# A change to a kernel

A Trainium2 kernel in Tile. Each change is traced through the code before it is run; then its result is given, and at the end why.

## The inputs

From the reference program:

~~~python
D_MODEL = 1024
BATCH = 1
SEQ = 1024
DEPTH = 4
GRID_W = 64
CTX_LEN = 256
N_MIXERS = 3
HEAD_DIM = 64
MIX_WIDTH = D_MODEL
A_HEADS = 16
A_KV_HEADS = 4
A_GROUP = A_HEADS // A_KV_HEADS
A_IN = A_HEADS * HEAD_DIM + 2 * A_KV_HEADS * HEAD_DIM + MIX_WIDTH
B_HEADS = MIX_WIDTH // HEAD_DIM
WIN_H = 8
WIN_W = 16
B_IN = 3 * B_HEADS * HEAD_DIM + MIX_WIDTH
C_HEADS = MIX_WIDTH // (2 * HEAD_DIM)
C_V_DIM = 2 * HEAD_DIM
C_IN = 2 * C_HEADS * 2 * HEAD_DIM + C_HEADS * C_V_DIM + MIX_WIDTH
N_A = (DEPTH + 2) // 3
N_B = (DEPTH + 1) // 3
N_C = DEPTH // 3
Q_BLOCK = 128
QB_ROWS = Q_BLOCK // GRID_W
ROPE_BASE = 10000.0
EPS = 1e-6
NEG_INF = -1e30
kernel_name = "hybrid_dit_interleaved_gqa_na_diff"
_drawn_inputs = setup_inputs
def setup_inputs(seed: int = 0) -> dict:
    key = jax.random.key(seed)
    ks = jax.random.split(key, 28)
    f32 = jnp.float32
    def nrm(k, shape, scale):
        return jax.random.normal(k, shape, f32) * scale
    def gain(k, shape):
        return 1.0 + 0.02 * jax.random.normal(k, shape, f32)
    d_in = D_MODEL ** -0.5
    d_mix = MIX_WIDTH ** -0.5
    return {
        "x": nrm(ks[0], (BATCH, SEQ, D_MODEL), 1.0),
        "c": nrm(ks[1], (BATCH, D_MODEL), 1.0),
        "ctx": nrm(ks[2], (BATCH, CTX_LEN, D_MODEL), 1.0),
        "c_ctx": nrm(ks[3], (D_MODEL,), 1.0),
        "norm_g": gain(ks[4], (DEPTH, D_MODEL)),
        "ada_w": nrm(ks[5], (DEPTH, D_MODEL, 3 * D_MODEL), 0.5 * d_in),
        "ada_b": nrm(ks[6], (DEPTH, 3 * D_MODEL), 0.01),
        "a_w_in": nrm(ks[7], (N_A, D_MODEL, A_IN), d_in),
        "a_q_g": gain(ks[8], (N_A, HEAD_DIM)),
        "a_k_g": gain(ks[9], (N_A, HEAD_DIM)),
        "a_w_out": nrm(ks[10], (N_A, MIX_WIDTH, D_MODEL), d_mix),
        "b_w_in": nrm(ks[11], (N_B, D_MODEL, B_IN), d_in),
        "b_q_g": gain(ks[12], (N_B, HEAD_DIM)),
        "b_k_g": gain(ks[13], (N_B, HEAD_DIM)),
        "b_rpb": nrm(ks[14], (N_B, B_HEADS, 2 * WIN_H - 1, 2 * WIN_W - 1), 0.1),
        "b_w_out": nrm(ks[15], (N_B, MIX_WIDTH, D_MODEL), d_mix),
        "c_w_in": nrm(ks[16], (N_C, D_MODEL, C_IN), d_in),
        "c_q_g": gain(ks[17], (N_C, HEAD_DIM)),
        "c_k_g": gain(ks[18], (N_C, HEAD_DIM)),
        "c_lam_q1": nrm(ks[19], (N_C, HEAD_DIM), 0.1),
        "c_lam_k1": nrm(ks[20], (N_C, HEAD_DIM), 0.1),
        "c_lam_q2": nrm(ks[21], (N_C, HEAD_DIM), 0.1),
        "c_lam_k2": nrm(ks[22], (N_C, HEAD_DIM), 0.1),
        "c_subln_g": gain(ks[23], (N_C, C_V_DIM)),
        "c_w_out": nrm(ks[24], (N_C, MIX_WIDTH, D_MODEL), d_mix),
    }
def setup_inputs(seed=0):
    import zlib
    import numpy as np
    out = dict(_drawn_inputs(seed))
    spreads = {}
    factors = {'norm_g': 8.0,
     'ada_b': 7.758,
     'a_q_g': 8.0,
     'a_k_g': 8.0,
     'b_q_g': 8.0,
     'b_k_g': 8.0,
     'b_rpb': 8.0,
     'c_q_g': 8.0,
     'c_k_g': 8.0,
     'c_lam_q1': 8.0,
     'c_lam_k1': 8.0,
     'c_lam_q2': 8.0,
     'c_lam_k2': 8.0,
     'c_subln_g': 8.0}
    for name, (base, spread) in spreads.items():
        noise = np.random.default_rng([zlib.crc32(name.encode()), seed]).standard_normal(out[name].shape)
        drawn = base * np.exp(spread * noise) if base else spread * noise
        out[name] = __import__('jax').numpy.asarray(drawn.astype(out[name].dtype))
    for name, factor in factors.items():
        out[name] = (out[name] * factor).astype(out[name].dtype)
    return out
~~~

## The kernel

This version passes the check below. Parts that the changes do not touch are left out, as marked.

~~~python
import math
from contextlib import ExitStack
import numpy as np
import concourse.bass as bass
import concourse.tile as tile
from concourse import mybir
from concourse.masks import make_identity
from concourse._compat import with_exitstack
F32 = mybir.dt.float32
F32R = mybir.dt.float32r
BF16 = mybir.dt.bfloat16
AF = mybir.ActivationFunctionType
ALU = mybir.AluOpType
AX = mybir.AxisListType
PSUM = bass.MemoryType.PSUM
DRAM = bass.MemoryType.DRAM
P = 128
D = 1024
KT = D // P
SEQ = 1024
CTX = 256
TOK = SEQ + CTX
HD = 64
GRID_W = 64
ROWS = SEQ // GRID_W
WIN_H, WIN_W = 8, 16
DEPTH = 4
EPS = 1e-6
ROPE_BASE = 10000.0
GROUPS = ((0, 4), (4, 4), (8, 2))
RPAD = 136
RLEN = 768
COLS = ((0, 24), (8, 32), (24, 32), (40, 24))
TSPAN = 480
def shape_constants():
# ... lines 36 to 43 left out
    rope = np.stack([np.tile(cos, (1, 4)), np.tile(sin, (1, 4))]).astype(np.float32)
    row, col = t // GRID_W, t % GRID_W
    cs = np.clip(col - WIN_W // 2, 0, GRID_W - WIN_W)
    rs = np.clip(row - WIN_H // 2, 0, ROWS - WIN_H)
    nc_, nr_ = GRID_W - WIN_W + 1, ROWS - WIN_H + 1
    sel = np.zeros((nc_ + nr_, SEQ), np.float32)
    pen = np.full((nc_ + nr_ + 1, TOK), -1e30, np.float32)
    for i in range(nc_):
        sel[i] = cs == i
# ... lines 53 to 59 left out
    sel = np.stack([sel, sel[:, order]])
    pen = np.stack([pen, np.concatenate([pen[:, order], pen[:, SEQ:]], 1)])
# ... lines 62 to 68 left out
def hl(scr):
    return [(scr, 0, False), (scr, 1, False)]
NSEL = (GRID_W - WIN_W + 1) + (ROWS - WIN_H + 1)
class Net:
    def __init__(self, ctx, tc, ins, out, depth):
        self.tc, self.nc, self.ins, self.out, self.depth = tc, tc.nc, ins, out, depth
        nc = self.nc
        self.sb = ctx.enter_context(tc.tile_pool(name="sb", bufs=1))
        self.ps = ctx.enter_context(tc.tile_pool(name="ps", bufs=1, space=PSUM))
        self.dr = ctx.enter_context(tc.tile_pool(name="dr", bufs=1, space=DRAM))
        self.n = 0
        self.consts()
    WHOLES, HALVES = 42, 12
    def uid(self, s):
        self.n += 1
        return f"{s}_{self.n}"
    def slot(self, shape, dt=F32, name="g"):
        w = int(np.prod(shape[1:]))
        assert w <= 1024
        if w <= 512:
            t = self.sb.tile([P, 512], dt, tag="h", name=self.uid(name), bufs=self.HALVES)
        else:
            t = self.sb.tile([P, 1024], dt, tag="g", name=self.uid(name), bufs=self.WHOLES)
        t = t[: shape[0], :w]
        if len(shape) == 3:
            t = t.rearrange("p (a b) -> p a b", b=shape[2])
        elif len(shape) == 4:
            t = t.rearrange("p (a b c) -> p a b c", b=shape[2], c=shape[3])
        return t
    def small(self, shape, tag, bufs, dt=F32):
        return self.sb.tile(shape, dt, tag=tag, name=self.uid(tag), bufs=bufs)
    def pa(self, name="pa"):
        return self.ps.tile([P, 1024], F32, tag="pa", name=self.uid(name), bufs=3)
    def pb(self, name="pb"):
        return self.ps.tile([P, 512], F32, tag="pb", name=self.uid(name), bufs=2)
    def dram(self, shape, dt=F32, name="d"):
        n = self.uid(name)
        return self.dr.tile(shape, dt, tag=n, name=n, bufs=1)
    def dma(self, out, in_):
        if out.dtype == F32R:
            out = out.bitcast(F32)
        if in_.dtype == F32R:
            in_ = in_.bitcast(F32)
        self.nc.sync.dma_start(out, in_)
    def round_act(self, out, in_, scale=1.0):
        self.nc.scalar.activation(out, in_, AF.Copy, scale=scale)
    def round_pool(self, out, in_):
        self.nc.gpsimd.tensor_scalar(out=out, in0=in_, scalar1=1.0, scalar2=0.0, op0=ALU.mult, op1=ALU.add)
    def sub(self, out, a, b):
        self.nc.vector.tensor_tensor(out, a, b, op=ALU.subtract)
    def rsqrt(self, ss, n, scale, extra=None):
        nc = self.nc
        r = self.small([P, 16], "rstd", 6)[:, :n]
        if extra is None:
            nc.gpsimd.tensor_scalar(out=r, in0=ss, scalar1=scale, scalar2=EPS, op0=ALU.mult, op1=ALU.add)
        else:
            nc.gpsimd.tensor_tensor(extra, extra, extra, op=ALU.mult)
            nc.gpsimd.tensor_scalar(out=extra, in0=extra, scalar1=EPS, scalar2=0.0, op0=ALU.mult, op1=ALU.add)
            nc.gpsimd.tensor_scalar(out=r, in0=ss, scalar1=scale, scalar2=0.0, op0=ALU.mult, op1=ALU.add)
            nc.gpsimd.tensor_tensor(r, r, extra, op=ALU.add)
        nc.gpsimd.tensor_tensor(r, r, self.mhalf[:, :n], op=ALU.pow)
        return r
    def consts(self):
        nc, sb, ins = self.nc, self.sb, self.ins
        c = lambda shape, name, dt=F32: sb.tile(shape, dt, tag=name, name=name, bufs=1)
# ... lines 134 to 159 left out
    def ada_steps(self, l, parts=(0, 1, 2)):
        nc, ins = self.nc, self.ins
# ... lines 162 to 165 left out
        st = {}
        def load(part, k):
            w = self.slot([P, D], name="adaw")
            self.dma(w, ins["ada_w"][l, k * P : (k + 1) * P, part * D : (part + 1) * D])
            st[part, k] = w
        def mult(part, ks):
            if ks[0] == 0:
                st["acc"] = self.pa("ada")
            for h in range(2):
                for k in ks:
# ... lines 176 to 183 left out
                    )
        def rows(part):
            st["rows"] = self.slot([P, D], name="adar")
            nc.scalar.activation(st["rows"], st["acc"], AF.Copy)
            self.dma(st["rows"][2:3], ins["ada_b"][l : l + 1, part * D : (part + 1) * D])
# ... lines 189 to 222 left out
            def step(i=i):
                if i < len(todo):
                    for k in range(4):
                        load(todo[i][0], todo[i][1] * 4 + k)
                if i:
                    p, h = todo[i - 1]
                    mult(p, [h * 4 + k for k in range(4)])
# ... lines 230 to 235 left out
    def new_h(self):
        self.h = {}
    def norm_rows(self, xn, x):
        nc = self.nc
        junk = self.small([P, D], "junk", 1, BF16)
        ss = self.small([P, 16], "ss", 4)[:, :1]
        nc.scalar.activation(junk, x, AF.Square, accum_out=ss)
        nc.vector.tensor_scalar_mul(xn, x, self.rsqrt(ss, 1, 1.0 / D))
    def transposed(self, xn):
        pt = self.pa("xT")
        for k in range(KT):
            self.nc.tensor.transpose(pt[:, k * P : (k + 1) * P], xn[:, k * P : (k + 1) * P], self.ident)
        return pt.rearrange("p (k c) -> p k c", c=P)
# ... lines 249 to 278 left out
    def h_op(self, which, t, k):
        o = (t % 2) * P
        return self.h[t // 2, k // 4][which][:, k % 4, o : o + P]
    def weight_steps(self, w, c0, width):
        n = 1024 // width
        parts = []
        def step(a):
            raw = self.slot([P, n, width], name="wraw")
            self.dma(raw, w[a * n * P : (a + 1) * n * P, c0 : c0 + width].rearrange("(k p) c -> p k c", p=P))
            hi = self.slot([P, n, width], F32R, "whi")
            lo = self.slot([P, n, width], F32R, "wlo")
            self.round_pool(hi, raw)
            self.sub(lo, raw, hi)
            parts.append((hi, lo))
        return (lambda which, k: parts[k // n][which][:, k % n, :]), [lambda a=a: step(a) for a in range(KT // n)]
    def weights(self, w, c0, width):
        f, steps = self.weight_steps(w, c0, width)
        for x in steps:
            x()
        return f
    PROD = ((0, 0), (0, 1), (1, 0))
# ... lines 300 to 302 left out
        ps = self.pa("proj").rearrange("p (t c) -> p t c", c=256)[:, :n, :]
# ... lines 304 to 318 left out
        ps = self.proj_tokens(wop, g).rearrange("p t (h d) -> p (t h) d", d=HD)
# ... lines 320 to 325 left out
        nc.vector.tensor_tensor(y, ps, rstd.unsqueeze(2).to_broadcast([P, m, HD]), op=ALU.mult)
# ... lines 327 to 355 left out
        hi = self.slot([P, 2, n * P], F32R, "qkhi")
        lo = self.slot([P, 2, n * P], F32R, "qklo")
# ... lines 358 to 379 left out
    def proj_v(self, wop, g, scr):
        t0, n = g
        ps = self.proj_tokens(wop, g)
        v = self.slot([P, n, 256], name="v")
        self.nc.scalar.activation(v, ps, AF.Copy)
        self.dma(scr[t0 * P : (t0 + n) * P, :].rearrange("(t p) c -> p t c", p=P), v)
    def proj_z_tokens(self, wop, g, scr, gain):
        t0, n = g
        ps = self.proj_tokens(wop, g)
        z = self.slot([P, n, 256], name="z")
        self.nc.scalar.activation(z, ps, AF.Silu)
        z3 = z.rearrange("p t (h d) -> p (t h) d", d=P)
        self.nc.gpsimd.tensor_tensor(z3, z3, gain.unsqueeze(1).to_broadcast([P, n * 2, P]), op=ALU.mult)
        self.dma(scr[t0 * P : (t0 + n) * P, :].rearrange("(t p) c -> p t c", p=P), z)
# ... lines 394 to 396 left out
        ps = self.pa("zT")
# ... lines 398 to 411 left out
    def run_blocks(self, w, blocks, lag=2):
        late = []
        nxt = self.first_w
        for i, (c0, steps) in enumerate(blocks):
            wop = nxt
            if i + 1 < len(blocks):
                nxt = self.weights(w, blocks[i + 1][0], 256)
            for f, args in steps:
                late.append(f(wop, *args()) if callable(args) else f(wop, *args))
                if len(late) > lag:
                    g = late.pop(0)
                    if g is not None:
                        g()
        for g in late:
            if g is not None:
                g()
    class Heads:
        def __init__(self, net, name, parts=2, w=TOK, swap=False):
            self.t = net.dram([4, parts, HD, w], F32R, name)
            self.parts, self.w, self.swap = parts, w, swap
        def ap(self, off, ap):
            return bass.AP(tensor=self.t.tensor, offset=self.t.offset + off, ap=ap)
        def at(self, i, part):
            if self.parts == 1:
                part = 0
            elif self.swap:
                part = 1 - part
            return (i * self.parts + part) * HD * self.w
        def write(self, part, b, t0, n):
            w = self.w
            return self.ap(self.at(2 * b, part) + t0, [[self.parts * HD * w, 2], [w, HD], [1, n]])
        def one(self, i, part, t0, n, heads=1):
            w = self.w
            ap = [[w, HD], [1, n]]
            if heads > 1:
                ap.insert(1, [self.parts * HD * w, heads])
            return self.ap(self.at(i, part) + t0, ap)
        def both(self, i, t0, n, heads=1):
            w = self.w
            ap = [[w, 2 * HD], [1, n]]
            if heads > 1:
                ap.insert(1, [2 * HD * w, heads])
            return self.ap(i * 2 * HD * w + t0, ap)
        def twice(self, i, part, t0, n):
            return self.ap(self.at(i, part) + t0, [[0, 2], [self.w, HD], [1, n]])
    def load_k(self, scr, i, n):
        nc = self.nc
        kc = self.slot([P, 2, n, CTX], F32R, "kc")
        self.dma(kc[:, 0], scr.both(i, SEQ, CTX, heads=n))
        self.dma(kc[0:HD, 1], scr.one(i, 0, SEQ, CTX, heads=n))
        nc.gpsimd.memset(kc[HD : HD + 1, 1].bitcast(F32), 1.0)
        out = []
        for h in range(n):
            k1 = self.slot([P, SEQ], F32R, "k1")
            k2 = self.slot([HD + 1, SEQ], F32R, "k2")
            self.dma(k1, scr.both(i + h, 0, SEQ))
            self.dma(k2[0:HD], scr.one(i + h, 0, 0, SEQ))
            nc.gpsimd.memset(k2[HD : HD + 1].bitcast(F32), 1.0)
            out.append(((k1, k2), kc[:, :, h, :]))
        return out
    @staticmethod
    def k_op(K, which, kt):
        lat, kc = K
        if kt < 8:
            return lat[which][:, kt * P : (kt + 1) * P]
        return kc[:, which, (kt - 8) * P : (kt - 7) * P]
    def load_q(self, scr, heads, t0, n):
        q1 = self.slot([P, 2, n], F32R, "q1")
        q2 = self.slot([HD + 1, 2, n], F32R, "q2")
        for hh, i in enumerate(heads):
            self.dma(q1[:, hh, :], scr.twice(i, 0, t0, n))
        self.dma(q2[0:HD], scr.one(heads[0], 1, t0, n, heads=2))
        return q1, q2
    def max_rows(self, M, n, dst, wide=False):
        nc = self.nc
        mm = self.small([P, 32], "mm", 2)[:, :n]
        nc.vector.tensor_reduce(out=mm, in_=M, axis=AX.X, op=ALU.max)
        pt = self.pa("mT") if wide else self.pb("mT")
        nc.tensor.transpose(pt[:n, :P], mm, self.ident)
        mr = self.small([32, P], "mr", 2, F32R)
        nc.scalar.activation(mr[:n], pt[:n, :P], AF.Copy, scale=-1.0)
        for d, lo, hi in dst:
            self.dma(d, mr[lo:hi])
    def split_out(self, og, scr, pair, t0, n):
        hi = self.slot([P, n], F32R, "oghi")
        lo = self.slot([P, n], F32R, "oglo")
        self.round_pool(hi, og)
        self.sub(lo, og, hi)
        for d, src in zip(scr, (hi, lo)):
            self.dma(d[:, pair, :n], src)
    def inverse(self, s, n):
        nc = self.nc
        r = self.slot([P, n], name="r0")
        nc.scalar.activation(r, s, AF.Ln)
        nc.scalar.activation(r, r, AF.Exp, scale=-1.0)
        nc.gpsimd.tensor_tensor(s, s, r, op=ALU.mult)
        nc.vector.scalar_tensor_tensor(out=r, in0=s, scalar=-2.0, in1=r, op0=ALU.add, op1=ALU.mult)
        return r
    class Unit:
        pass
    def softmax_unit(self, qscr, heads, Ks, vsrc, zscr, ogscr, pair, t0, n, kts, finish):
# ... lines 513 to 516 left out
        st = {}
        def load():
            st["q"] = self.load_q(qscr, heads, t0, n)
            st["K"] = Ks()
            st["M"] = self.small([P, 8, 2], "M", 2)
            st["v"] = vsrc()
        def max_lat(hh, qt):
            q1 = st["q"][0]
            ps = self.pa("sl")
            k1 = st["K"][hh][0][0]
            for c in range(2):
                nc.tensor.matmul(
                    ps[:, c * 512 : c * 512 + 512],
                    q1[:, hh, qt * P : (qt + 1) * P],
                    k1[:, c * 512 : c * 512 + 512],
                    start=True,
                    stop=True,
                )
            nc.vector.tensor_reduce(out=st["M"][:, hh * nq + qt, 0:1], in_=ps, axis=AX.X, op=ALU.max)
        def max_ctx(hh):
            q1 = st["q"][0]
            ps = self.pa("sc").rearrange("p (q k) -> p q k", k=CTX)
            kc = st["K"][hh][1]
            for qt in range(nq):
                nc.tensor.matmul(ps[:, qt, :], q1[:, hh, qt * P : (qt + 1) * P], kc[:, 0, :], start=True, stop=True)
            o = st["M"][:, hh * nq : (hh + 1) * nq, 1 if lat else 0]
            nc.vector.tensor_reduce(out=o, in_=ps[:, :nq, :], axis=AX.X, op=ALU.max)
        def rows():
            q2 = st["q"][1]
            d = q2[HD : HD + 1].rearrange("o h q -> o (h q)")
            self.max_rows(st["M"][:, : 2 * nq, : 2 if lat else 1], 2 * nq, [(d, 0, 2 * nq)])
        def scores(j, kt):
# ... lines 549 to 553 left out
            for hh in range(2):
                K = st["K"][hh]
# ... lines 556 to 562 left out
        u.load, u.rows = load, rows
        u.maxima = [lambda h=h, q=q: max_lat(h, q) for h in range(2) for q in range(nq)] if lat else []
        u.maxima += [lambda h=h: max_ctx(h) for h in range(2)]
        u.body, u.end = finish(st, scores, kts, n, nq, pair, t0, zscr, ogscr)
        return u
    def finish_chunk(self, o, accs, n, t0, zscr, ogscr, pair, wide=False):
        nc = self.nc
        sp = (self.pa("sum") if wide else self.pb("sum"))[:, :n]
        for a, acc in enumerate(accs):
            for hh in range(2):
                nc.tensor.matmul(
                    sp[hh * HD : (hh + 1) * HD, :],
                    self.ones[:, :HD],
                    acc[:, hh, :],
                    start=a == 0,
                    stop=a == len(accs) - 1,
                    tile_position=(0, hh * HD),
                )
        s = self.slot([P, n], name="s")
        nc.scalar.activation(s, sp, AF.Copy)
        z = self.slot([P, n], name="zl")
        self.dma(z, zscr[:, pair % 2, t0 : t0 + n])
        og = self.slot([P, n], name="og")
        nc.vector.tensor_tensor(og, o, z, op=ALU.mult)
        r = self.inverse(s, n)
        nc.vector.scalar_tensor_tensor(out=og, in0=og, scalar=-1.0, in1=r, op0=ALU.mult, op1=ALU.mult)
        self.split_out(og, ogscr, pair, t0, n)
    def finish_plain(self, st, scores, kts, n, nq, pair, t0, zscr, ogscr):
        nc = self.nc
        N = len(kts)
# ... lines 593 to 612 left out
        def body(j, kt):
            scores(j, kt)
            if j > 0:
                pv(j - 1, kts[j - 1])
            if j == N - 1:
                pv(j, kt)
        def end():
            accs = [st["acc", s] for s in range(2) if ("acc", s) in st]
            self.finish_chunk(st["o"], accs, n, t0, zscr, ogscr, pair)
        return [lambda j=j, kt=kt: body(j, kt) for j, kt in enumerate(kts)], end
    LEAD = 5
    def run_units(self, units, extra=()):
        pre = self.nc.scalar.preload_act_table_set("natural_log_exp_and_others")
        self.tc.keep_in_program_order(pre)
        ev = []
        t, prev = 0.0, 8.0
        for u in units:
            n = len(u.body)
            first = t - self.LEAD - prev
            ev.append((first - 6, u.load))
            if hasattr(u, "load2"):
                ev.append((t - self.LEAD - 2, u.load2))
            for i, m in enumerate(u.maxima):
                ev.append((first + prev * (i + 0.5) / len(u.maxima), m))
            ev.append((t - self.LEAD, u.rows))
            for i, b in enumerate(u.body):
                ev.append((t + i, b))
            ev.append((t + n + 0.5, u.end))
            t, prev = t + n, n
        for lo, hi, steps in extra:
            for i, x in enumerate(steps):
                ev.append((t * (lo + (hi - lo) * (i + 0.5) / len(steps)), x))
        for _, f in sorted(ev, key=lambda e: e[0]):
            f()
    def out_proj(self, l, wop, og, tiles):
# ... lines 648 to 650 left out
        self.new_h()
        new = {t: self.out[t * P : (t + 1) * P, :] if last else self.dram([P, D], name="xres") for t in tiles}
        def load(h, t):
            s = 0 if t < 8 else 1
            cs = slice(h * 512, h * 512 + 512)
            c, o = (t // 4, (t % 4) * P) if t < 8 else (2, (t - 8) * P)
            ot = []
            for w_ in range(2):
                a = self.slot([P, 8, P], F32R, "ogt")
                self.dma(a, og[c][w_][:, :, o : o + P])
                ot.append(a)
            if s not in gts:
                gts[s] = self.slot([P, D], name="gt")
                self.dma(gts[s], self.gate[l][s])
            if h == 0 or last:
                full = x = self.slot([P, 512], name="xo")
            else:
                full = self.slot([P, D], name="xo")
                self.dma(full[:, :512], new[t][:, :512])
                x = full[:, cs]
            self.dma(x, self.xres[t][:, cs])
            return ot, full, x
# ... lines 673 to 703 left out
    def first_block(self, l):
        kind, j = l % 3, l // 3
        return (self.ins[("a_w_in", "b_w_in", "c_w_in")[kind]][j], 1024, 256)
# ... lines 707 to 709 left out
        self.dma(gb, bass.AP(tensor=g.tensor, offset=g.offset, ap=[[0, P], [1, HD]]))
# ... lines 711 to 728 left out
    def layer_a(self, l, j, need_ctx, extra):
        ins = self.ins
# ... lines 731 to 739 left out
        def q_args(b, g):
            if not qtab:
                qtab.append(self.rope_tables(qg))
            return (g, hl(qscr[b])) + qtab[0]
        blocks = [(1024, [(self.proj_qk, (g, hl(kscr)) + ktab) for g in GROUPS])]
        blocks.append((1280, [(self.proj_v, (g, vscr)) for g in GROUPS]))
# ... lines 746 to 754 left out
        def vload():
            if not vt:
                for t0, n in GROUPS:
                    s = self.slot([P, n, 256], name="vl")
                    self.dma(s, vscr[t0 * P : (t0 + n) * P, :].rearrange("(t p) c -> p t c", p=P))
                    vt.append(s)
        cache = {}
        units = []
        def kget(g):
            if g not in cache:
                cache[g] = self.load_k(kscr, g, 1)
            return cache[g] * 2
        for g in range(4):
            def vsrc(g=g):
                vload()
                return lambda hh, kt: vt[kt // 4][:, kt % 4, g * HD : (g + 1) * HD]
            todo = [(c * 512, 512, list(range(10)), pr, og[c]) for c in range(2) for pr in range(2)]
            if need_ctx:
                todo += [(SEQ, CTX, [8, 9], pr, og[2]) for pr in range(2)]
            for t0, n, kts, pr, o in todo:
                units.append(
# ... lines 776 to 782 left out
    def bias_tables(self, rpb):
        nc = self.nc
        nh = rpb.shape[0]
        fwd = self.slot([nh, RLEN], name="rpbf")
        nc.vector.memset(fwd, 0.0)
        self.dma(
            fwd[:, RPAD : RPAD + 480].rearrange("h (r c) -> h r c", c=32)[:, :, 0:31], rpb
        )
        nc.vector.tensor_scalar_mul(fwd, fwd, HD**0.5)
        rev = self.slot([nh, RLEN], name="rpbr")
        nc.vector.tensor_copy(rev, fwd[:, ::-1])
        out = []
        for a in (fwd, rev):
            d = self.dram([nh, RLEN], name="rpb")
            self.dma(d, a)
            out.append(d)
        return out
    def load_bias(self, dst, tabs, h, i):
        d = tabs[1 - i]
        o = (RLEN - RPAD - 32 * 3 - 7 - TSPAN, RPAD + 32 * 10 + 23 + 1 - TSPAN)[i]
        self.dma(
            dst, bass.AP(tensor=d.tensor, offset=d.offset + h * RLEN + o, ap=[[32, 8], [1, 16], [1, TSPAN]])
        )
    MROW = HD + NSEL
    def unit_b(self, q, k, i0, tabs, h0, vsrc, zscr, ogs, pair, need_ctx):
        nc = self.nc
        u = self.Unit()
        st = {}
        R = self.MROW
        SC = HD**-0.5
        grid = lambda a: a.rearrange("p (r c) -> p r c", c=GRID_W)
        NM = 20 if need_ctx else 16
        def load():
            for hh in range(2):
                q2t = self.slot([R, SEQ], F32R, "q2t")
                self.dma(q2t[0:HD], q["t"].one(i0 + hh, 0, 0, SEQ))
                self.dma(q2t[HD:R], self.sel[1])
                k2n = self.slot([R, SEQ], F32R, "k2n")
                self.dma(k2n[0:HD], k["n"].one(i0 + hh, 0, 0, SEQ))
                self.dma(k2n[HD:R], self.pen[0, :NSEL, :SEQ])
                st["max", hh] = (q2t, k2n)
            c = self.slot([P, 4, CTX], F32R, "kc")
            self.dma(c[:, 0:2, :], k["t"].both(i0, SEQ, CTX, heads=2))
            self.dma(c[0:HD, 2:4, :], k["t"].one(i0, 0, SEQ, CTX, heads=2))
            for hh in range(2):
                self.dma(c[HD : R + 1, 2 + hh, :], self.pen[0, :, SEQ:])
            st["c"] = c
            st["T"] = []
            for i in range(2):
                T = self.slot([P, 2, TSPAN], name="bias")
                for hh in range(2):
                    self.load_bias(T[:, hh, :], tabs, h0 + hh, i)
                st["T"].append(T.rearrange("p h (r c) -> p h r c", c=32)[:, :, ::-1, ::-1])
            if need_ctx:
                qc = self.slot([P, 4, CTX], F32R, "qc")
                self.dma(qc[:, 0:2, :], q["n"].both(i0, SEQ, CTX, heads=2))
                self.dma(qc[0:HD, 2:4, :], q["n"].one(i0, 0, SEQ, CTX, heads=2))
                for hh in range(2):
                    self.dma(qc[HD:R, 2 + hh, :], self.sel[0, :, :CTX])
                st["qc"] = qc
            st["M"] = self.small([P, 20, 2], "Mb", 2)
        def load2():
            for hh in range(2):
                q1 = self.slot([P, SEQ], F32R, "q1")
                self.dma(q1, q["n"].both(i0 + hh, 0, SEQ))
                q2 = self.slot([R + 1, SEQ], F32R, "q2")
                self.dma(q2[0:HD], q["n"].one(i0 + hh, 0, 0, SEQ))
                self.dma(q2[HD:R], self.sel[0])
                k1 = self.slot([P, SEQ], F32R, "k1")
                self.dma(k1, k["t"].both(i0 + hh, 0, SEQ))
                k2 = self.slot([R + 1, SEQ], F32R, "k2")
                self.dma(k2[0:HD], k["t"].one(i0 + hh, 0, 0, SEQ))
                self.dma(k2[HD : R + 1], self.pen[1, :, :SEQ])
                st["h", hh] = (q1, q2, k1, k2)
            st["v"] = vsrc()
        def max_lat(j, half):
            r0, nr = (0, 11) if half == 0 else (4, 12)
            c0, ncol = COLS[j]
            qt = half * 4 + j
            n = nr * ncol
            ps = self.pa("sl").rearrange("p (h n) -> p h n", h=2)
            for hh in range(2):
                q2t, k2n = st["max", hh]
                nc.tensor.matmul(
                    ps[:, hh, :n],
                    q2t[:, qt * P : (qt + 1) * P],
                    grid(k2n)[:, r0 : r0 + nr, c0 : c0 + ncol],
                    start=True,
                    stop=True,
                )
            for hh in range(2):
                T = st["T"][0][:, hh, r0 - half * 8 + 4 :, c0 - j * 16 + 8 :][:, :nr, :ncol]
                junk = self.small([P, 384], "sj", 2)[:, :n].rearrange("p (r c) -> p r c", c=ncol)
                nc.vector.tensor_tensor_reduce(
                    out=junk, in0=ps[:, hh, :n].rearrange("p (r c) -> p r c", c=ncol), in1=T, scale=1.0,
                    scalar=-3e38, op0=ALU.add, op1=ALU.max, accum_out=st["M"][:, hh * 8 + j * 2 + half, 0:1],
                )
        def max_ctx(hh, half):
            ps = self.pa("sc").rearrange("p (q k) -> p q k", k=CTX)
            for j in range(2):
                for a in range(2):
                    qt = a * 4 + half * 2 + j
                    nc.tensor.matmul(
                        ps[:, j * 2 + a, :], st["max", hh][0][:, qt * P : (qt + 1) * P], st["c"][0:R, 2 + hh, :],
                        start=True, stop=True,
                    )
            o = st["M"][:, hh * 8 + half * 4 : hh * 8 + half * 4 + 4, 1]
            nc.vector.tensor_reduce(out=o, in_=ps, axis=AX.X, op=ALU.max)
        def max_cq():
            ps = self.pa("sc").rearrange("p (q k) -> p q k", k=CTX)
            for hh in range(2):
                for i in range(2):
                    nc.tensor.matmul(
                        ps[:, hh * 2 + i, :], st["qc"][0:R, 2 + hh, i * P : (i + 1) * P], st["c"][0:R, 2 + hh, :],
                        start=True, stop=True,
                    )
            nc.vector.tensor_reduce(out=st["M"][:, 16:20, 0], in_=ps, axis=AX.X, op=ALU.max)
            nc.vector.tensor_copy(st["M"][:, 16:20, 1], st["M"][:, 16:20, 0])
        def rows():
            dst = []
            for hh in range(2):
                q2 = grid(st["h", hh][1][R : R + 1])
                for j in range(4):
                    i = hh * 8 + j * 2
                    dst.append((q2[:, :, j * 16 : j * 16 + 16], i, i + 2))
            if need_ctx:
                dst.append((st["qc"][R : R + 1, 2:4, :].rearrange("o h q -> o (h q)"), 16, 20))
            self.max_rows(st["M"][:, :NM, :], NM, dst, wide=True)
        def cq(kt):
            ps = self.pa("st").rearrange("p (h q) -> p h q", q=CTX)
            ks = slice(kt * P, (kt + 1) * P)
            for hh in range(2):
                nc.tensor.matmul(ps[:, hh, :], st["c"][:, hh, ks], st["qc"][:, hh, :], start=True, stop=False)
                nc.tensor.matmul(
                    ps[:, hh, :], st["c"][0 : R + 1, 2 + hh, ks], st["qc"][0 : R + 1, 2 + hh, :], start=False, stop=True
                )
            p = self.slot([P, 2, CTX], name="p")
            nc.scalar.activation(p, ps[:, 0:2, :], AF.Exp, scale=SC)
            st["cq", kt] = p
        def cq_end():
            o = self.pa("oc")[:, :CTX]
            for kt in range(2):
                for hh in range(2):
                    nc.tensor.matmul(
                        o[hh * HD : (hh + 1) * HD, :], st["v"](hh, 8 + kt), st["cq", kt][:, hh, :],
                        start=kt == 0, stop=kt == 1, tile_position=(0, hh * HD),
                    )
            self.finish_chunk(o, [st["cq", 0], st["cq", 1]], CTX, SEQ, zscr, ogs[2], pair, wide=True)
        def scores_ctx(kt, chunk):
            ps = self.pa("st").rearrange("p (h q) -> p h q", h=2)
            ks, cs = slice(kt * P, (kt + 1) * P), slice(chunk * 512, chunk * 512 + 512)
            for hh in range(2):
                q1, q2 = st["h", hh][:2]
                nc.tensor.matmul(ps[:, hh, :], st["c"][:, hh, ks], q1[:, cs], start=True, stop=False)
                nc.tensor.matmul(ps[:, hh, :], st["c"][0 : R + 1, 2 + hh, ks], q2[:, cs], start=False, stop=True)
            p = self.slot([P, 2, 512], name="p")
            nc.scalar.activation(p, ps, AF.Exp, scale=SC)
            st["pc", kt, chunk] = p
        def pv_ctx(chunk):
            o = st["o", chunk] = self.pb("o")
            for kt in range(2):
                for hh in range(2):
                    nc.tensor.matmul(
                        o[hh * HD : (hh + 1) * HD, :], st["v"](hh, 8 + kt), st["pc", kt, chunk][:, hh, :],
                        start=kt == 0, stop=False, tile_position=(0, hh * HD), skip_group_check=True,
                    )
            a = st["acc", chunk] = st["pc", 0, chunk]
            nc.gpsimd.tensor_tensor(a, a, st["pc", 1, chunk], op=ALU.add)
        def geom(half, j):
            r0, nr = (0, 12) if half == 0 else (5, 11)
            return (r0, nr) + COLS[j]
        def scores_lat(half, j):
            r0, nr, c0, ncol = geom(half, j)
            n = nr * ncol
            ps = self.pa("st").rearrange("p (h q) -> p h q", h=2)[:, :, :n]
            ks = slice((half * 4 + j) * P, (half * 4 + j + 1) * P)
            for hh in range(2):
                q1, q2, k1, k2 = st["h", hh]
                qs = lambda a: grid(a)[:, r0 : r0 + nr, c0 : c0 + ncol]
                nc.tensor.matmul(ps[:, hh, :], k1[:, ks], qs(q1), start=True, stop=False)
                nc.tensor.matmul(ps[:, hh, :], k2[:, ks], qs(q2), start=False, stop=True)
            T = st["T"][1][:, :, r0 - half * 8 + 3 :, c0 - j * 16 + 8 :][:, :, :nr, :ncol]
            p = self.slot([P, 2, nr, ncol], name="p")
            nc.vector.tensor_tensor(p, ps.rearrange("p h (r c) -> p h r c", c=ncol), T, op=ALU.add)
            nc.scalar.activation(p, p, AF.Exp, scale=SC)
            st["pl"] = p
        def pv_lat(half, j):
            r0, nr, c0, ncol = geom(half, j)
            p = st["pl"]
            for b in range(2):
                a, z = max(r0, b * 8), min(r0 + nr, b * 8 + 8)
                for hh in range(2):
                    nc.tensor.matmul(
                        grid(st["o", b][hh * HD : (hh + 1) * HD, :])[:, a - b * 8 : z - b * 8, c0 : c0 + ncol],
                        st["v"](hh, ("t", half * 4 + j)),
                        p[:, hh, a - r0 : z - r0, :],
                        start=False, stop=True, tile_position=(0, hh * HD), skip_group_check=True,
                    )
                acc = st["acc", b].rearrange("p h (r c) -> p h r c", c=GRID_W)
                acc = acc[:, :, a - b * 8 : z - b * 8, c0 : c0 + ncol]
                nc.gpsimd.tensor_tensor(acc, acc, p[:, :, a - r0 : z - r0, :], op=ALU.add)
        def end():
            for b in range(2):
                self.finish_chunk(st["o", b], [st["acc", b]], 512, b * 512, zscr, ogs[b], pair, wide=True)
        u.load, u.load2, u.rows, u.end = load, load2, rows, end
        u.maxima = [lambda j=j, h=h: max_lat(j, h) for j in range(4) for h in range(2)]
        u.maxima += [lambda h=h, a=a: max_ctx(h, a) for h in range(2) for a in range(2)]
        u.body = []
        if need_ctx:
            u.maxima.append(max_cq)
            u.body += [lambda: cq(0), lambda: (cq(1), cq_end())]
        lat = [(a, j) for a in range(2) for j in range(4)]
        calls = [[lambda k=k, c=c: scores_ctx(k, c)] for c in range(2) for k in range(2)]
        calls[2].append(lambda: pv_ctx(0))
# ... lines 997 to 1003 left out
    def layer_b(self, l, j, need_ctx, extra):
        ins, nc = self.ins, self.nc
# ... lines 1006 to 1012 left out
        H = self.Heads
        kscr = [{"n": H(self, "kn", 1, SEQ), "t": H(self, "kt", swap=True)} for _ in range(4)]
        qscr = [{"n": H(self, "qn"), "t": H(self, "qt", 1, SEQ)} for _ in range(4)]
        kout = lambda d: [(d["n"], 0, False), (d["t"], 0, True), (d["t"], 1, True)]
        qout = lambda d: [(d["n"], 0, False), (d["n"], 1, False), (d["t"], 0, True)]
        vscr = [self.dram([TOK, 256], name="v") for _ in range(4)]
        zscr = [self.dram([P, 2, TOK], name="z") for _ in range(4)]
        blocks = []
        for b in range(4):
            blocks.append((1024 + b * 256, [(self.proj_qk, (g, kout(kscr[b]), None, gains[1])) for g in GROUPS]))
            blocks.append((b * 256, [(self.proj_qk, (g, qout(qscr[b]), None, gains[0])) for g in qgroups]))
            blocks.append((2048 + b * 256, [(self.proj_v, (g, vscr[b])) for g in GROUPS]))
        for b in range(4):
            blocks.append(
                (3072 + b * 256, [(self.proj_z_feats, (h, g, zscr[b])) for h in range(2) for g in qgroups])
            )
        self.run_blocks(w, blocks)
        og = [[self.dram([P, 8, 512], F32R, "og") for _ in range(2)] for _ in range(3)]
        self.sel = self.dram([2, NSEL, SEQ], F32R, "sel")
        self.pen = self.dram([2, NSEL + 1, TOK], F32R, "pen")
        for dst, src, w in ((self.sel, ins["sel"], SEQ), (self.pen, ins["pen"], TOK)):
            for o in range(2):
                for c0 in range(0, w, 1024):
                    n = min(1024, w - c0)
                    raw = self.slot([src.shape[1], n], name="raw")
                    self.dma(raw, src[o, :, c0 : c0 + n])
                    r = self.slot([src.shape[1], n], F32R, name="rawr")
                    nc.vector.tensor_copy(r, raw)
                    self.dma(dst[o, :, c0 : c0 + n], r)
        tabs = self.bias_tables(ins["b_rpb"][j])
        cache = {}
        def vget(b):
            if b not in cache:
                vt, vx = [], []
                for half in range(2):
                    s = self.slot([P, 4, 256], name="vl")
                    vt.append(s)
                    d = vscr[b]
                    for jj in range(4):
                        off = d.offset + (half * 8 * GRID_W + jj * 16) * 256
                        self.dma(
                            s[:, jj, :],
                            bass.AP(tensor=d.tensor, offset=off, ap=[[GRID_W * 256, 8], [256, 16], [1, 256]]),
                        )
                s = self.slot([P, 2, 256], name="vl")
                self.dma(s, vscr[b][SEQ:, :].rearrange("(t p) c -> p t c", p=P))
                cache[b] = (vt, s)
            return cache[b]
# ... lines 1061 to 1063 left out
                def vsrc(b=b, pr=pr):
                    vt, vc = vget(b)
                    def v(hh, kt):
                        c = slice((2 * pr + hh) * HD, (2 * pr + hh + 1) * HD)
                        if isinstance(kt, tuple):
                            return vt[kt[1] // 4][:, kt[1] % 4, c]
                        return vc[:, kt - 8, c]
                    return v
# ... lines 1072 to 1079 left out
        nc, ins = self.nc, self.ins
# ... lines 1081 to 1094 left out
    def finish_c(self, st, scores, kts, n, nq, pair, t0, zscr, ogscr):
        nc = self.nc
        N = len(kts)
        def body(j, kt):
# ... lines 1099 to 1108 left out
            else:
                a = st["acc", side]
                eng.tensor_tensor(a, a, p, op=ALU.add)
        def end():
            sp = self.pa("sum").rearrange("p (m q) -> p m q", m=2)[:, :, :n]
            for a in range(2):
                for m in range(2):
                    nc.tensor.matmul(
                        sp[:, m, :], self.ones, st["acc", a][:, m, :], start=a == 0, stop=a == 1, skip_group_check=True
                    )
            s = self.slot([P, 2, n], name="s")
            nc.scalar.activation(s, sp, AF.Copy)
            r = self.slot([P, n], name="r0")
            nc.scalar.activation(r, s[:, 1, :], AF.Ln)
            nc.scalar.activation(r, r, AF.Exp, scale=-1.0)
            nc.gpsimd.tensor_tensor(s[:, 1, :], s[:, 1, :], r, op=ALU.mult)
            nc.vector.scalar_tensor_tensor(out=r, in0=s[:, 1, :], scalar=-2.0, in1=r, op0=ALU.add, op1=ALU.mult)
            nc.vector.scalar_tensor_tensor(
                out=r, in0=r, scalar=self.lam, in1=s[:, 0, :], op0=ALU.mult, op1=ALU.mult
            )
            st8 = self.pb("s0T").rearrange("p (q c) -> p q c", q=4)[:, :nq, :]
            for q in range(nq):
                nc.tensor.transpose(st8[:, q, :], s[:, 0, q * P : (q + 1) * P], self.ident)
            s0 = self.small([P, 16], "s0", 4)[:, :nq]
            nc.vector.tensor_copy(s0, st8[:, :, 0])
            o = self.pb("o").rearrange("p (q d) -> p q d", d=P)[:, :nq, :]
            for j, kt in enumerate(kts):
                p = st["p", j]
                eng = nc.gpsimd if j % 2 else nc.vector
                eng.tensor_tensor(p[:, 1, :], p[:, 1, :], r, op=ALU.mult)
                eng.tensor_tensor(p[:, 0, :], p[:, 0, :], p[:, 1, :], op=ALU.add)
                for q in range(nq):
                    nc.tensor.matmul(
                        o[:, q, :], p[:, 0, q * P : (q + 1) * P], st["v"](kt), start=j == 0 and q == 0, stop=j == N - 1, skip_group_check=True
                    )
            sq = self.slot([P, nq, P], name="sq")
            nc.scalar.activation(sq, o, AF.Square)
            ss = self.small([P, 16], "ss", 4)[:, :nq]
            nc.vector.tensor_reduce(out=ss, in_=sq, axis=AX.X, op=ALU.add)
            rstd = self.rsqrt(ss, nq, 1.0 / P, extra=s0)
            y = self.slot([P, nq, P], name="y")
            nc.vector.tensor_tensor(y, o, rstd.unsqueeze(2).to_broadcast([P, nq, P]), op=ALU.mult)
            z = self.slot([P, nq, P], name="zl")
            self.dma(
                z,
                zscr[t0 : t0 + n, (pair % 2) * P : (pair % 2 + 1) * P].rearrange("(q p) d -> p q d", p=P),
            )
            nc.gpsimd.tensor_tensor(y, y, z, op=ALU.mult)
            pt = self.pb("oT")[:, :n]
            for q in range(nq):
                nc.tensor.transpose(pt[:, q * P : (q + 1) * P], y[:, q, :], self.ident)
            hi = self.slot([P, n], F32R, "oghi")
            lo = self.slot([P, n], F32R, "oglo")
            self.round_act(hi, pt)
            self.sub(lo, pt, hi)
            for d, src in zip(ogscr, (hi, lo)):
                self.dma(d[:, pair, :n], src)
        return [lambda j=j, kt=kt: body(j, kt) for j, kt in enumerate(kts)], end
    def layer_c(self, l, j, need_ctx, extra):
        ins, nc = self.ins, self.nc
# ... lines 1169 to 1173 left out
        self.dma(sg, bass.AP(tensor=g.tensor, offset=g.offset + j * P, ap=[[0, P], [1, P]]))
# ... lines 1175 to 1181 left out
        def q_args(b, g):
            if not qtab:
                qtab.append(self.rope_tables(ins["c_q_g"][j : j + 1]))
            return (g, hl(qscr[b])) + qtab[0]
# ... lines 1186 to 1199 left out
        def kget(b, i):
            if (b, i) not in kc:
                kc[b, i] = self.load_k(kscr[b], i, 2)
            return kc[b, i]
        def vget(b):
            if b not in vc:
                vc[b] = []
                for t0, n in GROUPS:
                    s = self.slot([P, n, 256], name="vl")
                    self.dma(s, vscr[b][t0 * P : (t0 + n) * P, :].rearrange("(t p) c -> p t c", p=P))
                    vc[b].append(s)
            return vc[b]
# ... lines 1212 to 1214 left out
                def vsrc(b=b, pr=pr):
                    vt = vget(b)
                    return lambda kt: vt[kt // 4][:, kt % 4, pr * P : (pr + 1) * P]
# ... lines 1218 to 1230 left out
        ins, depth = self.ins, self.depth
# ... lines 1232 to 1269 left out
def build(ctx: ExitStack, tc: tile.TileContext, ins, out, depth=DEPTH):
    Net(ctx, tc, ins, out, depth).run()
_INS = [
# ... lines 1273 to 1277 left out
def kernel(**inputs):
# ... lines 1279 to 1285 left out
    for n, a in feeds.items():
        arrays[f"in_{n}_dram"] = a
        args[n] = nc.dram_tensor(f"in_{n}_dram", a.shape, mybir.dt.from_np(a.dtype), kind="ExternalInput").ap()
    out = nc.dram_tensor("out_0_dram", (SEQ, D), F32, kind="ExternalOutput").ap()
# ... lines 1290 to 1294 left out
~~~

## The check

Each version is built for the chip and then run in the instruction-level simulator with its race detector on. The run must end, and the outputs must be finite and agree with the reference within bounds. A version can fail by a data race, a semaphore race, a deadlock, NaN or inf, wrong values, a read of memory that it has not written, or a refusal by the build. The simulator fills memory that was never written with NaN and refuses most reads of bytes that still belong to an earlier tile. Tile gives a tile its slot at its first write; tiles of one tag take their slots in the order in which the code first writes them, while other ready work may be reordered; a deadlock over slots is found when the kernel is built.

## Change 1, to the kernel above

~~~diff
--- before.py
+++ after.py
@@ -491,7 +491,7 @@
         mr = self.small([32, P], "mr", 2, F32R)
         nc.scalar.activation(mr[:n], pt[:n, :P], AF.Copy, scale=-1.0)
         for d, lo, hi in dst:
-            self.dma(d, mr[lo:hi])
+            nc.scalar.dma_start(d.bitcast(F32), mr[lo:hi].bitcast(F32))
     def split_out(self, og, scr, pair, t0, n):
         hi = self.slot([P, n], F32R, "oghi")
         lo = self.slot([P, n], F32R, "oglo")
@@ -632,8 +632,12 @@
             ev.append((first - 6, u.load))
             if hasattr(u, "load2"):
                 ev.append((t - self.LEAD - 2, u.load2))
+            wait = 0
+            if hasattr(u, "load_max"):
+                ev.append((first, u.load_max))
+                wait = 1.5
             for i, m in enumerate(u.maxima):
-                ev.append((first + prev * (i + 0.5) / len(u.maxima), m))
+                ev.append((first + wait + (prev - wait) * (i + 0.5) / len(u.maxima), m))
             ev.append((t - self.LEAD, u.rows))
             for i, b in enumerate(u.body):
                 ev.append((t + i, b))
@@ -804,6 +808,27 @@
             dst, bass.AP(tensor=d.tensor, offset=d.offset + h * RLEN + o, ap=[[32, 8], [1, 16], [1, TSPAN]])
         )
     MROW = HD + NSEL
+    def window_tiles(self):
+        nc, R = self.nc, self.MROW
+        self.sel_c = self.dram([NSEL, CTX], F32R, "sel")
+        self.pen_c = self.dram([NSEL + 1, CTX], F32R, "pen")
+        def fill(dst, src):
+            raw = self.slot([P, src.shape[1]], name="raw")
+            self.dma(raw[HD : HD + src.shape[0]], src)
+            for d in dst:
+                nc.vector.tensor_copy(d[HD : HD + src.shape[0]], raw[HD : HD + src.shape[0]])
+        new = lambda n: self.slot([P, SEQ], F32R, n)
+        self.win_max = [(new("q2t"), new("k2n")) for _ in range(2)]
+        self.win = [[(new("q2"), new("k2")) for _ in range(2)] for _ in range(2)]
+        sel, pen = self.ins["sel"], self.ins["pen"]
+        fill([a for a, _ in self.win_max], sel[1])
+        fill([b for _, b in self.win_max], pen[0, :NSEL, :SEQ])
+        fill([a for w in self.win for a, _ in w], sel[0])
+        fill([b for w in self.win for _, b in w], pen[1, :, :SEQ])
+        for d, src in ((self.sel_c, sel[0, :, :CTX]), (self.pen_c, pen[0, :, SEQ:])):
+            t = self.slot([P, CTX], F32R, "rawr")
+            fill([t], src)
+            self.dma(d, t[HD : HD + src.shape[0]])
     def unit_b(self, q, k, i0, tabs, h0, vsrc, zscr, ogs, pair, need_ctx):
         nc = self.nc
         u = self.Unit()
@@ -812,20 +837,18 @@
         SC = HD**-0.5
         grid = lambda a: a.rearrange("p (r c) -> p r c", c=GRID_W)
         NM = 20 if need_ctx else 16
+        def load_max():
+            for hh in range(2):
+                q2t, k2n = self.win_max[hh]
+                self.dma(q2t[0:HD], q["t"].one(i0 + hh, 0, 0, SEQ))
+                self.dma(k2n[0:HD], k["n"].one(i0 + hh, 0, 0, SEQ))
+                st["max", hh] = (q2t, k2n)
         def load():
-            for hh in range(2):
-                q2t = self.slot([R, SEQ], F32R, "q2t")
-                self.dma(q2t[0:HD], q["t"].one(i0 + hh, 0, 0, SEQ))
-                self.dma(q2t[HD:R], self.sel[1])
-                k2n = self.slot([R, SEQ], F32R, "k2n")
-                self.dma(k2n[0:HD], k["n"].one(i0 + hh, 0, 0, SEQ))
-                self.dma(k2n[HD:R], self.pen[0, :NSEL, :SEQ])
-                st["max", hh] = (q2t, k2n)
             c = self.slot([P, 4, CTX], F32R, "kc")
             self.dma(c[:, 0:2, :], k["t"].both(i0, SEQ, CTX, heads=2))
             self.dma(c[0:HD, 2:4, :], k["t"].one(i0, 0, SEQ, CTX, heads=2))
             for hh in range(2):
-                self.dma(c[HD : R + 1, 2 + hh, :], self.pen[0, :, SEQ:])
+                self.dma(c[HD : R + 1, 2 + hh, :], self.pen_c)
             st["c"] = c
             st["T"] = []
             for i in range(2):
@@ -838,21 +861,18 @@
                 self.dma(qc[:, 0:2, :], q["n"].both(i0, SEQ, CTX, heads=2))
                 self.dma(qc[0:HD, 2:4, :], q["n"].one(i0, 0, SEQ, CTX, heads=2))
                 for hh in range(2):
-                    self.dma(qc[HD:R, 2 + hh, :], self.sel[0, :, :CTX])
+                    self.dma(qc[HD:R, 2 + hh, :], self.sel_c)
                 st["qc"] = qc
             st["M"] = self.small([P, 20, 2], "Mb", 2)
         def load2():
             for hh in range(2):
                 q1 = self.slot([P, SEQ], F32R, "q1")
                 self.dma(q1, q["n"].both(i0 + hh, 0, SEQ))
-                q2 = self.slot([R + 1, SEQ], F32R, "q2")
-                self.dma(q2[0:HD], q["n"].one(i0 + hh, 0, 0, SEQ))
-                self.dma(q2[HD:R], self.sel[0])
                 k1 = self.slot([P, SEQ], F32R, "k1")
                 self.dma(k1, k["t"].both(i0 + hh, 0, SEQ))
-                k2 = self.slot([R + 1, SEQ], F32R, "k2")
+                q2, k2 = self.win[pair % 2][hh]
+                self.dma(q2[0:HD], q["n"].one(i0 + hh, 0, 0, SEQ))
                 self.dma(k2[0:HD], k["t"].one(i0 + hh, 0, 0, SEQ))
-                self.dma(k2[HD : R + 1], self.pen[1, :, :SEQ])
                 st["h", hh] = (q1, q2, k1, k2)
             st["v"] = vsrc()
         def max_lat(j, half):
@@ -865,8 +885,8 @@
                 q2t, k2n = st["max", hh]
                 nc.tensor.matmul(
                     ps[:, hh, :n],
-                    q2t[:, qt * P : (qt + 1) * P],
-                    grid(k2n)[:, r0 : r0 + nr, c0 : c0 + ncol],
+                    q2t[0:R, qt * P : (qt + 1) * P],
+                    grid(k2n)[0:R, r0 : r0 + nr, c0 : c0 + ncol],
                     start=True,
                     stop=True,
                 )
@@ -883,7 +903,7 @@
                 for a in range(2):
                     qt = a * 4 + half * 2 + j
                     nc.tensor.matmul(
-                        ps[:, j * 2 + a, :], st["max", hh][0][:, qt * P : (qt + 1) * P], st["c"][0:R, 2 + hh, :],
+                        ps[:, j * 2 + a, :], st["max", hh][0][0:R, qt * P : (qt + 1) * P], st["c"][0:R, 2 + hh, :],
                         start=True, stop=True,
                     )
             o = st["M"][:, hh * 8 + half * 4 : hh * 8 + half * 4 + 4, 1]
@@ -934,7 +954,9 @@
             for hh in range(2):
                 q1, q2 = st["h", hh][:2]
                 nc.tensor.matmul(ps[:, hh, :], st["c"][:, hh, ks], q1[:, cs], start=True, stop=False)
-                nc.tensor.matmul(ps[:, hh, :], st["c"][0 : R + 1, 2 + hh, ks], q2[:, cs], start=False, stop=True)
+                nc.tensor.matmul(
+                    ps[:, hh, :], st["c"][0 : R + 1, 2 + hh, ks], q2[0 : R + 1, cs], start=False, stop=True
+                )
             p = self.slot([P, 2, 512], name="p")
             nc.scalar.activation(p, ps, AF.Exp, scale=SC)
             st["pc", kt, chunk] = p
@@ -960,7 +982,7 @@
                 q1, q2, k1, k2 = st["h", hh]
                 qs = lambda a: grid(a)[:, r0 : r0 + nr, c0 : c0 + ncol]
                 nc.tensor.matmul(ps[:, hh, :], k1[:, ks], qs(q1), start=True, stop=False)
-                nc.tensor.matmul(ps[:, hh, :], k2[:, ks], qs(q2), start=False, stop=True)
+                nc.tensor.matmul(ps[:, hh, :], k2[0 : R + 1, ks], qs(q2[0 : R + 1]), start=False, stop=True)
             T = st["T"][1][:, :, r0 - half * 8 + 3 :, c0 - j * 16 + 8 :][:, :, :nr, :ncol]
             p = self.slot([P, 2, nr, ncol], name="p")
             nc.vector.tensor_tensor(p, ps.rearrange("p h (r c) -> p h r c", c=ncol), T, op=ALU.add)
@@ -984,7 +1006,7 @@
         def end():
             for b in range(2):
                 self.finish_chunk(st["o", b], [st["acc", b]], 512, b * 512, zscr, ogs[b], pair, wide=True)
-        u.load, u.load2, u.rows, u.end = load, load2, rows, end
+        u.load, u.load_max, u.load2, u.rows, u.end = load, load_max, load2, rows, end
         u.maxima = [lambda j=j, h=h: max_lat(j, h) for j in range(4) for h in range(2)]
         u.maxima += [lambda h=h, a=a: max_ctx(h, a) for h in range(2) for a in range(2)]
         u.body = []
@@ -1028,17 +1050,7 @@
             )
         self.run_blocks(w, blocks)
         og = [[self.dram([P, 8, 512], F32R, "og") for _ in range(2)] for _ in range(3)]
-        self.sel = self.dram([2, NSEL, SEQ], F32R, "sel")
-        self.pen = self.dram([2, NSEL + 1, TOK], F32R, "pen")
-        for dst, src, w in ((self.sel, ins["sel"], SEQ), (self.pen, ins["pen"], TOK)):
-            for o in range(2):
-                for c0 in range(0, w, 1024):
-                    n = min(1024, w - c0)
-                    raw = self.slot([src.shape[1], n], name="raw")
-                    self.dma(raw, src[o, :, c0 : c0 + n])
-                    r = self.slot([src.shape[1], n], F32R, name="rawr")
-                    nc.vector.tensor_copy(r, raw)
-                    self.dma(dst[o, :, c0 : c0 + n], r)
+        self.window_tiles()
         tabs = self.bias_tables(ins["b_rpb"][j])
         cache = {}
         def vget(b):
~~~

### Trace

1. The hunks in order.
- `max_rows`: the row DMAs move from `self.dma` (SP queue) to `nc.scalar.dma_start`, with both sides bitcast to F32.
- `run_units`: an optional `load_max` event at `first`; maxima are squeezed into `prev - wait`.
- `window_tiles`: twelve F32R tiles of tag "g" (4 in `win_max`, 8 in `win`), four "g" `raw` tiles, "h" tiles `raw` and `rawr`, and DRAM `sel_c` and `pen_c`.
- `unit_b.load`: loses q2t/k2n and reads `pen_c` and `sel_c`. `load_max` writes rows 0:64 of `win_max`.
- `load2`: q2 and k2 come from `self.win[pair % 2][hh]`.
- Matmuls: partition slices `0:R` and `0 : R + 1`.
- `layer_b`: the DRAM sel/pen block gives way to `self.window_tiles()`.

2. Is the scalar-queue DMA legal, and does it see finished data? The Trainium skill's DMA page lists SP and ACT as the HWDGE issuers and needs no cast here: `d` and `mr` are both F32R, and both become F32. `self.dma` made the same two bitcasts on the same objects. `mr` is written by `nc.scalar.activation(mr[:n], ...)` on the same engine. Queue order alone would not prove that write complete, but the read after write is on a tile, so the framework's semaphore covers it. `mr` with 2 buffers is likewise released only after its DMAs. The destination row has later matmul readers and earlier ones, all tracked on the tile. Each of these dependencies points backward in program order, so a blocking ACT queue has no cycle from this line. Closed.

3. Constants. `NSEL` = (64-16+1) + (16-8+1) = 49 + 9 = 58. R = 64 + 58 = 122. sel is [2, 58, 1024] and pen is [2, 59, 1280]. In `fill`, the sel slices occupy partitions 64..121 and `pen[1, :, :SEQ]` partitions 64..122. Input and output of `tensor_copy` both start at 64 and span at most 59 partitions. Both are SBUF, F32 to F32R, as in the removed `nc.vector.tensor_copy(r, raw)`, so rounding is unchanged. Rows 0..63 of `raw` are never read.

4. Do the contents match the old ones? Old q2t took `self.sel[1]`; new fills `sel[1]`. Old k2n took `self.pen[0, :NSEL, :SEQ]`; new the same. Old q2 took `self.sel[0]`; old k2 `self.pen[1, :, :SEQ]`; both same. `pen_c` is `pen[0, :, SEQ:]`, [59, 256], into `c[HD : R + 1, ...]`, 59 rows. `sel_c` is `sel[0, :, :CTX]`, [58, 256], into `qc[HD:R, ...]`, 58 rows. All six agree.
`sel_c` reaches `self.dma` unsliced and F32R, so `bitcast` is called on a whole tile. Tiles elsewhere take `.rearrange`, `.tensor` and `.offset` directly, as in `self.pa("proj").rearrange`, so access-pattern methods are available on them.

5. Is any matmul row unwritten now that tiles have 128 partitions? `max_lat` reads `q2t[0:R]` and `grid(k2n)[0:R, ...]`: 0..63 by `load_max`, 64..121 by `fill`. `max_ctx` uses `[0:R, ...]` against `st["c"][0:R, ...]`. `scores_ctx` and `scores_lat` read q2 and k2 on `0 : R + 1`: row 122 of k2 is pen's 59th row, and row 122 of q2 is written by `rows()`. The four `(q2[:, :, j * 16 : j * 16 + 16], i, i + 2)` pieces cover all 1024 columns of that row. No reader goes beyond 122. The unsliced `k1[:, ks]` and `q1` tiles are wholly written by `both`.

6. Is the single `win_max` pair overwritten before its reader? For unit u, `first = t - LEAD - prev`, where t - prev is the previous unit's t. So `first` equals that unit's `t - LEAD`, the end of its maxima. Its last maximum lies at first_prev + 1.5 + (prev-1.5)·(N-0.5)/N, strictly before. Its `rows` shares the key but does not touch `win_max`, and the sort is stable anyhow. The new maxima start after `first + 1.5`. Unit 0: t = 0, prev = 8, `first` = -13; load at -19, `load_max` at -13, maxima from above -11.5, load2 at -7, rows at -5. With 13 maxima, the spacing is 6.5/13. Program order is right, and the write after read on the shared tile is tracked. `st["max", hh]` exists before any maximum uses it.

7. Does alternating `win` suffice? load2 of u lies at t - 7. Unit u-2's last body lies at t - n - 1, with n the body length of u-1. The printed calls hold four `scores_ctx` lists and eight (half, j) pairs, plus two with ctx; the exact assembly is in left-out lambdas. Any n of 7 or more puts u-2's reads first. Unit u-1 is active from t - n and must hold the other pair. `pair` is passed in a left-out line, but `zscr[:, pair % 2, ...]` and `vsrc(b=b, pr=pr)` with heads `2 * pr + hh` tie `pair % 2` to pr. `rows` writes row 122 at t - 5, after load2, into the unit's own q2. `end` reads `acc` and `ones`, not `win`.

8. Could the twelve long-lived "g" tiles deadlock the 42 slots? Around t_{u-1} - 7, three units overlap. Old: unit u-2 held at most 4 (c, two T, qc) + 8 from load2 = 12; u-1 held 8 + 8 = 16; u held 8 after its load at t_{u-1} - 11: at most 36 in all. New: 12 permanent, then at most 8, 8 and 4: at most 32. v and p tiles are unchanged. Near the end, `win_max` dies after the last unit's maxima, and the other `win` half after the last-but-one unit; then the last unit holds what it held before. At the start, `fill` needs 12 + 4 `raw` in first-write order, and none of those waits on a later first write: `raw` is freed by its own copies, and earlier tiles by the earlier blocks. The "h" use is two short-lived tiles per CTX fill. Demand falls, and no cycle appears.

9. Other units: without `load_max`, `wait = 0` gives the old expression. Removed names `self.sel` and `self.pen` have no printed reader left. `w` in `layer_b` is no longer rebound after `run_blocks`; no later use of it is printed.

10. Weighing: every suspicion ended on a line. The riskiest new access is the in-place refill of `win[pair % 2]` at t - 7, closed by event order after unit u-2's body and by tile dependency tracking; next is the row DMA from ACT, closed by its read after write on `mr`. The remaining doubt sits in left-out lines: the unit order and slot use of `extra`. The forecast is a pass.

Verdict before the run: it passes the check (chance of passing: 85 in 100).

### Result

The version passed the check.

## Why change 1 passed

A near version produced NaN or inf:

~~~text
NonfiniteError: dt.float32@st_2086_13609_set:[[1024, 128], [1, 1024]]_acted has 3 nonfinite elements, 0.002288818359375%
~~~

From that version to this one:

~~~diff
--- before.py
+++ after.py
@@ -492,5 +492,5 @@
         nc.scalar.activation(mr[:n], pt[:n, :P], AF.Copy, scale=-1.0)
         for d, lo, hi in dst:
-            nc.sync.dma_start(d.bitcast(F32), mr[lo:hi].bitcast(F32))
+            nc.scalar.dma_start(d.bitcast(F32), mr[lo:hi].bitcast(F32))
     def split_out(self, og, scr, pair, t0, n):
         hi = self.slot([P, n], F32R, "oghi")
@@ -633,6 +633,10 @@
             if hasattr(u, "load2"):
                 ev.append((t - self.LEAD - 2, u.load2))
+            wait = 0
+            if hasattr(u, "load_max"):
+                ev.append((first, u.load_max))
+                wait = 1.5
             for i, m in enumerate(u.maxima):
-                ev.append((first + prev * (i + 0.5) / len(u.maxima), m))
+                ev.append((first + wait + (prev - wait) * (i + 0.5) / len(u.maxima), m))
             ev.append((t - self.LEAD, u.rows))
             for i, b in enumerate(u.body):
@@ -834,5 +838,5 @@
         grid = lambda a: a.rearrange("p (r c) -> p r c", c=GRID_W)
         NM = 20 if need_ctx else 16
-        def load():
+        def load_max():
             for hh in range(2):
                 q2t, k2n = self.win_max[hh]
@@ -840,4 +844,5 @@
                 self.dma(k2n[0:HD], k["n"].one(i0 + hh, 0, 0, SEQ))
                 st["max", hh] = (q2t, k2n)
+        def load():
             c = self.slot([P, 4, CTX], F32R, "kc")
             self.dma(c[:, 0:2, :], k["t"].both(i0, SEQ, CTX, heads=2))
@@ -1002,5 +1007,5 @@
             for b in range(2):
                 self.finish_chunk(st["o", b], [st["acc", b]], 512, b * 512, zscr, ogs[b], pair, wide=True)
-        u.load, u.load2, u.rows, u.end = load, load2, rows, end
+        u.load, u.load_max, u.load2, u.rows, u.end = load, load_max, load2, rows, end
         u.maxima = [lambda j=j, h=h: max_lat(j, h) for j in range(4) for h in range(2)]
         u.maxima += [lambda h=h, a=a: max_ctx(h, a) for h in range(2) for a in range(2)]
~~~

The weakest place is the single `win_max` pair: `self.win_max = [(new("q2t"), new("k2n")) for _ in range(2)]` holds one q2t/k2n per head, and every unit refills it. Dependency tracking orders accesses only in the order the code emits them, so the emission order must be right.

The line that keeps it right is `ev.append((first, u.load_max))`. For a later unit, `first` equals the previous unit's `t - self.LEAD`, and all of that unit's maxima sort before it.

The near version did the refill inside `load`, queued at `first - 6`. For unit 1, `first` is -5, so its refill sat at -11. Unit 0's maxima run from -13 to -5; with 13 of them, 10 come after -11 and 9 of these read unit 1's rows. The row maxima then belong partly to other heads. A maximum that is too small leaves `AF.Exp` with a large positive argument.

The message fits: it names an activation result on an `st` tensor of 128 by 1024, with 3 nonfinite elements of 131072. Likely that is `nc.scalar.activation(p, ps, AF.Exp, scale=SC)` in `scores_ctx`, whose `ps` comes from `self.pa("st")`; the message names no pair. The rule comes from the code. The same wrong order would be emitted for the chip (not run).

The trace in hindsight. The forecast was right. Step 6 decided it: it put `load_max` at -13, and each later refill after the previous unit's last maximum. Recounts hold: NSEL 58, R 122, 12 lasting tiles, at most 36 slots before against at most 32 after in the overlap of step 8. Step 10 ranked the `win[pair % 2]` refill as riskiest, while the near version failed on `win_max`, which step 6 had closed. Step 7 rested on left-out lines for the body length and for how `pair` alternates; steps 9 and 10 left `w`, the unit order and `extra` open. The pass shows that none of these broke this run.

To carry over. When per-unit tiles become one shared tile refilled in place, compute the event time of each refill against the previous unit's last read, since tracked dependencies follow the emitted order and cannot correct it.
